# A change to a kernel

A Trainium2 kernel in Tile. Each change is traced through the code before it is run; then its result is given, and at the end why.

## The inputs

From the reference program:

~~~python
D_MODEL = 1024
BATCH = 1
SEQ = 256
DEPTH = 2
CHUNK = 64
Q_BLOCK = 128
HEAD_DIM = 64
N_HEADS_TOTAL = D_MODEL // HEAD_DIM
N_HEADS_B = N_HEADS_TOTAL // 4
N_HEADS_A = (N_HEADS_TOTAL - N_HEADS_B) // 2
N_HEADS_C = N_HEADS_TOTAL - N_HEADS_A - N_HEADS_B
DIFF_QK_DIM = HEAD_DIM // 2
DIFF_V_DIM = HEAD_DIM
WIDTH_A = N_HEADS_A * HEAD_DIM
WIDTH_B = N_HEADS_B * DIFF_V_DIM
WIDTH_C = N_HEADS_C * HEAD_DIM
B_QK_WIDTH = N_HEADS_B * 2 * DIFF_QK_DIM
D_MIX = WIDTH_A + WIDTH_B + WIDTH_C
IN_COLS = 3 * WIDTH_A + 2 * B_QK_WIDTH + WIDTH_B + 3 * WIDTH_C
LEFT_CHUNKS = 8
BAND = (LEFT_CHUNKS + 1) * CHUNK
REL_CLIP = 128
D_FF = 2816
NORM_EPS = 1e-6
NEG_INF = -1e30
FFN_RESIDUAL_WEIGHT = 0.5
kernel_name = "hybrid_chunk_causal_hymba_encoder"
_drawn_inputs = setup_inputs
def setup_inputs(seed: int = 0) -> dict:
    key = jax.random.key(seed)
    ks = jax.random.split(key, 32)
    f32 = jnp.float32
    def nrm(k, shape, scale):
        return jax.random.normal(k, shape, f32) * scale
    def gain(k, shape):
        return 1.0 + 0.05 * jax.random.normal(k, shape, f32)
    L = DEPTH
    return {
        "x": jax.random.normal(ks[0], (BATCH, SEQ, D_MODEL), f32),
        "ffn1_pre_g": gain(ks[1], (L, D_MODEL)),
        "ffn1_w_gate": nrm(ks[2], (L, D_MODEL, D_FF), D_MODEL ** -0.5),
        "ffn1_w_up": nrm(ks[3], (L, D_MODEL, D_FF), D_MODEL ** -0.5),
        "ffn1_w_down": nrm(ks[4], (L, D_FF, D_MODEL), D_FF ** -0.5),
        "ffn1_post_g": gain(ks[5], (L, D_MODEL)),
        "mix_pre_g": gain(ks[6], (L, D_MODEL)),
        "w_in": nrm(ks[7], (L, D_MODEL, IN_COLS), D_MODEL ** -0.5),
        "rel_bias": nrm(ks[8], (L, N_HEADS_A, 2 * REL_CLIP + 1), 0.2),
        "diff_lambda_q1": nrm(ks[9], (L, DIFF_QK_DIM), 0.1),
        "diff_lambda_k1": nrm(ks[10], (L, DIFF_QK_DIM), 0.1),
        "diff_lambda_q2": nrm(ks[11], (L, DIFF_QK_DIM), 0.1),
        "diff_lambda_k2": nrm(ks[12], (L, DIFF_QK_DIM), 0.1),
        "diff_subln_g": gain(ks[13], (L, DIFF_V_DIM)),
        "w_out": nrm(ks[14], (L, D_MIX, D_MODEL), D_MIX ** -0.5),
        "mix_post_g": gain(ks[15], (L, D_MODEL)),
        "ffn2_pre_g": gain(ks[16], (L, D_MODEL)),
        "ffn2_w_gate": nrm(ks[17], (L, D_MODEL, D_FF), D_MODEL ** -0.5),
        "ffn2_w_up": nrm(ks[18], (L, D_MODEL, D_FF), D_MODEL ** -0.5),
        "ffn2_w_down": nrm(ks[19], (L, D_FF, D_MODEL), D_FF ** -0.5),
        "ffn2_post_g": gain(ks[20], (L, D_MODEL)),
    }
def setup_inputs(seed=0):
    import zlib
    import numpy as np
    out = dict(_drawn_inputs(seed))
    spreads = {}
    factors = {'diff_lambda_q1': 3.978, 'diff_lambda_k1': 8.0}
    for name, (base, spread) in spreads.items():
        noise = np.random.default_rng([zlib.crc32(name.encode()), seed]).standard_normal(out[name].shape)
        drawn = base * np.exp(spread * noise) if base else spread * noise
        out[name] = __import__('jax').numpy.asarray(drawn.astype(out[name].dtype))
    for name, factor in factors.items():
        out[name] = (out[name] * factor).astype(out[name].dtype)
    return out
~~~

## The kernel

This version passes the check below. Lines that stand in the diff are not repeated here, as marked.

~~~python
import math
from contextlib import ExitStack
import concourse.bass as bass
import concourse.tile as tile
from concourse import mybir
from concourse._compat import with_exitstack
# ... lines 7 to 12 stand in the diff
P = 128
SEQ = 256
D = 1024
KT = D // P
DFF = 2816
KF = DFF // P
DEPTH = 2
CLIP = 128
NH_A, NH_B, NH_C = 6, 4, 6
QA, KA, VA = 0, 384, 768
QB, KB, VB = 1152, 1408, 1664
QC, KC, VC = 1920, 2304, 2688
YA, YB, YC = 0, 384, 640
EPS = 1e-6
NEG = -1e30
BIG = 1e30
# ... lines 29 to 42 stand in the diff
        ap, kt, n = self.src[i]
        raw = self.raw_pool.tile([P, CH], F32, tag="raw", name=f"raw{i}")
# ... lines 45 to 81 stand in the diff
    tc: tile.TileContext,
    x, f1_pre, f1_gate, f1_up, f1_down, f1_post,
    m_pre, w_in, rel_map, lq1, lk1, lq2, lk2, sub_g, w_out, m_post,
    f2_pre, f2_gate, f2_up, f2_down, f2_post,
# ... lines 86 to 91 stand in the diff
    act = ctx.enter_context(tc.tile_pool(name="act", bufs=1))
    work = ctx.enter_context(tc.tile_pool(name="work", bufs=2))
    small = ctx.enter_context(tc.tile_pool(name="small", bufs=4))
# ... lines 95 to 102 stand in the diff
    for l in range(DEPTH):
        norms += [(f1_pre, f1_post, l), (m_pre, m_post, l), (f2_pre, f2_post, l)]
    pre_tiles, post_tiles = {}, {}
    def load_pre(i):
        if i < len(norms):
            pre_tiles[i] = work.tile([P, D], F32, tag="gpre", name=f"gpre{i}", bufs=1)
            nc.gpsimd.dma_start(pre_tiles[i], row_bcast(norms[i][0], norms[i][2], D))
    def load_post(i):
# ... lines 111 to 117 stand in the diff
    nc.gpsimd.memset(mhalf, -0.5)
    stream = Stream(nc, raw_pool, split_pool)
    def rows(ap, l, k0, k1, c0, c1):
        return ap[l, k0 * P : k1 * P, c0:c1].rearrange("(k p) n -> p k n", p=P)
    def plan_ffn(gate, up, down, l):
        g = {}
        for key, ap, c0 in (("g", gate, 0), ("u", up, 0), ("g", gate, 1), ("u", up, 1)):
            for h in range(2):
                stream.add(rows(ap, l, 4 * h, 4 * h + 4, c0 * 256, c0 * 256 + 256), 4, 256)
        for f in range(4, KF, 2):
            for ap in (gate, up):
                for j in range(2):
                    c = (f + j) * P
                    stream.add(rows(ap, l, 0, KT, c, c + P), KT, P)
        for k in range(KF):
            stream.add(rows(down, l, k, k + 1, 0, D), 1, D)
    V_CUTS = ((0, 3), (3, 6), (6, 8))
    QK_TILES = (
        [c for j in range(3) for c in (QC + j * P, KC + j * P)]
# ... lines 137 to 143 stand in the diff
                stream.add(rows(w_in, l, k0, k1, c, c + 384), k1 - k0, 384)
        for h in range(2):
            stream.add(rows(w_in, l, 4 * h, 4 * h + 4, VB, VB + 256), 4, 256)
        for c in QK_TILES:
            stream.add(rows(w_in, l, 0, KT, c, c + P), KT, P)
        for k in OUT_ORDER:
            stream.add(rows(w_out, l, k, k + 1, 0, D), 1, D)
    for l in range(DEPTH):
        plan_ffn(f1_gate, f1_up, f1_down, l)
# ... lines 153 to 159 stand in the diff
    nc.gpsimd.memset(ones, 1.0)
    nc.gpsimd.memset(negmask, 0.0)
    nc.gpsimd.affine_select(out=negmask, in_=negmask, compare_op=ALU.is_gt, fill=NEG, base=0,
# ... lines 163 to 212 stand in the diff
        nc.tensor.matmul(ps, lhsT=al, rhs=bh, start=False, stop=last)
    def tokens_out(ps, xTh, xTl, chunks, t):
        k, total = 0, sum(stream.src[c][1] for c in chunks)
        ts = slice(t * P, t * P + P)
        for c in chunks:
            wh, wl = stream.get(c)
            for j in range(stream.src[c][1]):
                mm3(ps, xTh[:, k, ts], xTl[:, k, ts], wh[:, j, :], wl[:, j, :], k == 0, k == total - 1)
                k += 1
    def cols_out(ps, xTh, xTl, c):
# ... lines 223 to 272 stand in the diff
            pt = psum.tile([P, 2, P], F32, tag="rot", name=f"pth{i}_{p}_{t}")
            for j in range(2):
# ... lines 275 to 289 stand in the diff
            cc = stream.used
            pg = psum.tile([P, 2, SEQ], F32, tag="rot", name=f"pg{i}_{f}")
            for j in range(2):
# ... lines 293 to 315 stand in the diff
        nc.vector.scalar_tensor_tensor(dneg, dist, -1.0, dist, ALU.mult, ALU.min)
        for h in range(NH_B):
# ... lines 318 to 326 stand in the diff
        lv = small.tile([P, 4, 32], F32, tag="lv", name=f"lv{l}", bufs=1)
        for j, ap in enumerate((lq1, lk1, lq2, lk2)):
            nc.gpsimd.dma_start(lv[:, j, :], row_bcast(ap, l, 32))
        gsub = small.tile([P, 64], F32, tag="gsub", name=f"gsub{l}", bufs=1)
        nc.gpsimd.dma_start(gsub, row_bcast(sub_g, l, 64))
        lp = small.tile([P, 2, 32], F32, tag="lp", name=f"lp{l}", bufs=1)
        ls = small.tile([P, 4], F32, tag="ls", name=f"ls{l}", bufs=1)
        for m in range(2):
            nc.vector.tensor_mul(lp[:, m, :], lv[:, 2 * m, :], lv[:, 2 * m + 1, :])
        nc.vector.tensor_reduce(ls[:, 0:2], lp, AX.X, ALU.add)
        nc.scalar.activation(ls[:, 2:4], ls[:, 0:2], AF.Exp)
        nlam = small.tile([P, 1], F32, tag="nlam", name=f"nlam{l}", bufs=1)
# ... lines 339 to 361 stand in the diff
            cols_out(pp, xTh, xTl, stream.used)
            if f % 2 == 0:
# ... lines 364 to 370 stand in the diff
            q, k = qkT[b : b + 64, fq, :], qkT[b : b + 64, fk, :]
# ... lines 372 to 387 stand in the diff
            nc.tensor.matmul(u[:, 0:P], lhsT=tri, rhs=sp[:, 0:P], start=True, stop=True)
            nc.tensor.matmul(u[:, P:256], lhsT=tri, rhs=sp[:, P:256], start=True, stop=False)
            nc.tensor.matmul(u[:, P:256], lhsT=ones, rhs=sp[:, 256:384], start=False, stop=True)
            nc.tensor.matmul(u[:, 256:384], lhsT=tri, rhs=sp[:, 256:384], start=True, stop=True)
            nc.vector.tensor_sub(z, z, u)
            nc.scalar.activation(e, z, AF.Exp)
            yield
            o = psum.tile([P, 2, 64], F32, tag="acc", name=f"o_{nm}")
            vs = slice(YC + 64 * h, YC + 64 * h + 64)
            nc.tensor.matmul(o[:, 0, :], lhsT=e[:, 0:P], rhs=v[:, 0, vs], start=True, stop=True)
            nc.tensor.matmul(o[:, 1, :], lhsT=e[:, P:256], rhs=v[:, 0, vs], start=True, stop=False)
            nc.tensor.matmul(o[:, 1, :], lhsT=e[:, 256:384], rhs=v[:, 1, vs], start=False, stop=True)
# ... lines 400 to 406 stand in the diff
                nc.vector.tensor_reduce(st[:, t : t + 1], p[:, a:b], AX.X, ALU.max, negate=True)
                nc.scalar.activation(p[:, a:b], p[:, a:b], AF.Exp, bias=st[:, t : t + 1],
                                     accum_out=st[:, 2 + t : 3 + t])
            return p, st
        def weighted(nm, p, vs, tag):
# ... lines 412 to 418 stand in the diff
            nc.tensor.matmul(o[:, 0, :], lhsT=w[:, 0, :], rhs=v[:, 0, vs], start=True, stop=True)
            nc.tensor.matmul(o[:, 1, :], lhsT=w[:, 1, :], rhs=v[:, 0, vs], start=True, stop=False)
            nc.tensor.matmul(o[:, 1, :], lhsT=w[:, 2, :], rhs=v[:, 1, vs], start=False, stop=True)
            yield o
        def scores(nm, q, k, tag):
            s = psum.tile([P, 384], F32, tag=tag, name=f"s_{nm}")
            nc.tensor.matmul(s[:, 0:P], lhsT=q[:, 0:P], rhs=k[:, 0:P], start=True, stop=True)
            nc.tensor.matmul(s[:, P:384], lhsT=q[:, P:SEQ], rhs=k, start=True, stop=True)
            return s
        def head_b(h):
            fq, fk = 6 + 2 * (h // 2), 7 + 2 * (h // 2)
            ps = []
            for m in range(2):
                b = 64 * (h % 2) + 32 * m
                s = scores(f"b{l}_{h}_{m}", qkT[b : b + 32, fq, :], qkT[b : b + 32, fk, :], "acc")
                ps.append(soft(f"b{l}_{h}_{m}", s, alibi[:, h, :], ("ta", "tb")[m]))
            (p0, st0), (p1, st1) = ps
            ri = small.tile([P, 4], F32, tag="ri", name=f"rib{l}_{h}")
            nc.vector.reciprocal(ri[:, 0:2], st0[:, 2:4])
            nc.vector.reciprocal(ri[:, 2:4], st1[:, 2:4])
            fac = small.tile([P, 2], F32, tag="fac", name=f"fac{l}_{h}")
            nc.vector.scalar_tensor_tensor(fac, st0[:, 2:4], nlam, ri[:, 2:4], ALU.mult, ALU.mult)
            for t, (a, b) in enumerate(((0, P), (P, 384))):
                nc.vector.scalar_tensor_tensor(p0[:, a:b], p1[:, a:b], fac[:, t : t + 1], p0[:, a:b],
                                               ALU.mult, ALU.add)
            yield
            vs = slice(YB + 64 * h, YB + 64 * h + 64)
            o = None
            for o in weighted(f"b{l}_{h}", p0, vs, "acc"):
                if o is None:
                    yield
            for t in range(2):
                nc.vector.tensor_scalar(y[:, t, vs], o[:, t, :], ri[:, t : t + 1], None, ALU.mult)
            yield
# ... lines 453 to 463 stand in the diff
            nm = f"a{l}_{h}"
            fq, fk, b = 10 + 2 * (h // 2), 11 + 2 * (h // 2), 64 * (h % 2)
            s = scores(nm, qkT[b : b + 64, fq, :], qkT[b : b + 64, fk, :], "rot")
            p, st = soft(nm, s, biasA[:, h, :], "ta")
            ri = small.tile([P, 2], F32, tag="ri", name=f"ria{l}_{h}")
            nc.vector.reciprocal(ri, st[:, 2:4])
            yield
            vs = slice(YA + 64 * h, YA + 64 * h + 64)
            o = None
            for o in weighted(nm, p, vs, "rot"):
                if o is None:
                    yield
            for t in range(2):
                nc.scalar.activation(y[:, t, vs], o[:, t, :], AF.Copy, scale=ri[:, t : t + 1])
            yield
        def turn(k, yTh, yTl):
            pt = psum.tile([P, 2, P], F32, tag="rot", name=f"pty{l}_{k}")
# ... lines 481 to 540 stand in the diff
    "diff_lambda_k2", "diff_subln_g", "w_out", "mix_post_g",
    "ffn2_pre_g", "ffn2_w_gate", "ffn2_w_up", "ffn2_w_down", "ffn2_post_g",
]
_OUTS = [((1, SEQ, D), "float32")]
def kernel(**inputs):
    import numpy as _np
    import concourse.bacc as _bacc
    import concourse.tile as _tile
    from concourse import mybir as _mybir
    from concourse.bass_utils import run_bass_kernel_spmd as _run
    nc = _bacc.Bacc("TRN2", target_bir_lowering=False, num_devices=1)
    rb = _np.asarray(inputs["rel_bias"])
    dist = _np.clip(P + _np.arange(P)[:, None] - _np.arange(SEQ)[None, :], -CLIP, CLIP) + CLIP
    inputs = dict(inputs, rel_map=rb[:, :, dist].transpose(0, 2, 1, 3))
    arrays, args = {}, []
    for name in _INS:
        a = _np.ascontiguousarray(inputs[name])
        arrays[f"in_{name}_dram"] = a
        args.append(nc.dram_tensor(f"in_{name}_dram", a.shape, _mybir.dt.from_np(a.dtype), kind="ExternalInput").ap())
    for i, (shape, dtype) in enumerate(_OUTS):
        dt = _mybir.dt.from_np(_np.dtype(dtype))
        args.append(nc.dram_tensor(f"out_{i}_dram", shape, dt, kind="ExternalOutput").ap())
    with _tile.TileContext(nc) as tc:
        trunk_kernel(tc, *args)
    r = _run(nc, [arrays], core_ids=[0])
    got = tuple(r.results[0][f"out_{i}_dram"] for i in range(len(_OUTS)))
    return got[0]
~~~

## The check

Each version is built for the chip and then run in the instruction-level simulator with its race detector on. The run must end, and the outputs must be finite and agree with the reference within bounds. A version can fail by a data race, a semaphore race, a deadlock, NaN or inf, wrong values, a read of memory that it has not written, or a refusal by the build. The simulator fills memory that was never written with NaN and refuses most reads of bytes that still belong to an earlier tile. Tile gives a tile its slot at its first write; tiles of one tag take their slots in the order in which the code first writes them, while other ready work may be reordered; a deadlock over slots is found when the kernel is built.

## Change 1, to the kernel above

~~~diff
--- before.py
+++ after.py
@@ -7,6 +7,7 @@
 from concourse.masks import make_identity
 F32 = mybir.dt.float32
 F32R = mybir.dt.float32r
+BF16 = mybir.dt.bfloat16
 AF = mybir.ActivationFunctionType
 ALU = mybir.AluOpType
 AX = mybir.AxisListType
@@ -29,14 +30,15 @@
 CH = 1152
 NRAW = 4
 NSPLIT = 9
+TA = 4
 class Stream:
     def __init__(self, nc, raw_pool, split_pool):
         self.nc, self.raw_pool, self.split_pool = nc, raw_pool, split_pool
         self.src, self.raw, self.parts = [], {}, {}
-        self.loaded = self.cut = self.used = 0
+        self.loaded = self.cut = self.used = self.piece = 0
     def add(self, ap, kt, n):
         self.src.append((ap, kt, n))
-    def _load(self):
+    def load(self):
         i = self.loaded
         if i >= len(self.src):
             return
@@ -45,37 +47,35 @@
         self.nc.sync.dma_start(raw[:, : kt * n].rearrange("p (k n) -> p k n", n=n), ap)
         self.raw[i] = raw
         self.loaded += 1
-    def _cut(self):
-        i = self.cut
-        if i >= len(self.src):
-            return
-        _, kt, n = self.src[i]
-        m = kt * n
-        raw = self.raw.pop(i)
-        hi = self.split_pool.tile([P, CH], F32R, tag="whi", name=f"whi{i}")
-        lo = self.split_pool.tile([P, CH], F32R, tag="wlo", name=f"wlo{i}")
-        half = m // 2
-        for a, b in ((0, half), (half, m)):
-            self.nc.scalar.copy(hi[:, a:b], raw[:, a:b])
-            self.nc.vector.tensor_sub(lo[:, a:b], raw[:, a:b], hi.bitcast(F32)[:, a:b])
-        self.parts[i] = (
-            hi[:, :m].rearrange("p (k n) -> p k n", n=n),
-            lo[:, :m].rearrange("p (k n) -> p k n", n=n),
-        )
-        self.cut += 1
-        self._load()
-    def begin(self):
-        for _ in range(NRAW):
-            self._load()
-        for _ in range(NSPLIT):
-            self._cut()
+    def ahead(self, pieces):
+        for _ in range(pieces):
+            i = self.cut
+            if i >= len(self.src) or i >= self.used + NSPLIT:
+                return
+            _, kt, n = self.src[i]
+            m = kt * n
+            if self.piece == 0:
+                self.hi = self.split_pool.tile([P, CH], F32R, tag="whi", name=f"whi{i}")
+                self.lo = self.split_pool.tile([P, CH], F32R, tag="wlo", name=f"wlo{i}")
+            a, b = ((0, m // 2), (m // 2, m))[self.piece]
+            raw = self.raw[i]
+            self.nc.scalar.copy(self.hi[:, a:b], raw[:, a:b])
+            self.nc.vector.tensor_sub(self.lo[:, a:b], raw[:, a:b], self.hi.bitcast(F32)[:, a:b])
+            self.piece += 1
+            if self.piece == 2:
+                self.parts[i] = (
+                    self.hi[:, :m].rearrange("p (k n) -> p k n", n=n),
+                    self.lo[:, :m].rearrange("p (k n) -> p k n", n=n),
+                )
+                self.raw.pop(i)
+                self.cut, self.piece = i + 1, 0
+                self.load()
     def get(self, i):
         return self.parts[i]
     def done(self, n=1):
         for _ in range(n):
             self.parts.pop(self.used)
             self.used += 1
-            self._cut()
 @with_exitstack
 def trunk_kernel(
     ctx: ExitStack,
@@ -86,6 +86,7 @@
     out,
 ):
     nc = tc.nc
+    ctx.enter_context(tc.manual_schedule())
     const = ctx.enter_context(tc.tile_pool(name="const", bufs=1))
     raw_pool = ctx.enter_context(tc.tile_pool(name="raw_pool", bufs=NRAW))
     split_pool = ctx.enter_context(tc.tile_pool(name="split_pool", bufs=NSPLIT))
@@ -95,8 +96,8 @@
     psum = ctx.enter_context(tc.tile_pool(name="psum", bufs=4, space=bass.MemoryType.PSUM))
     xs = const.tile([P, 2, D], F32, name="xs")
     x_t = x.rearrange("b (t p) d -> (b p) t d", p=P)
-    for t in range(2):
-        nc.sync.dma_start(xs[:, t, :], x_t[:, t, :])
+    nc.sync.dma_start(xs[:, 0, :512], x_t[:, 0, :512])
+    nc.scalar.dma_start(xs[:, 0, 512:], x_t[:, 0, 512:])
     def row_bcast(ap2d, row, n):
         return ap2d[row : row + 1, :n].broadcast_to([P, n])
     norms = []
@@ -111,7 +112,9 @@
         if i < len(norms):
             post_tiles[i] = work.tile([P, D], F32, tag="gpost", name=f"gpost{i}", bufs=1)
             nc.gpsimd.dma_start(post_tiles[i], row_bcast(norms[i][1], norms[i][2], D))
-    load_pre(0)
+    pre_tiles[0] = work.tile([P, D], F32, tag="gpre", name="gpre0", bufs=1)
+    nc.scalar.dma_start(pre_tiles[0], row_bcast(f1_pre, 0, D))
+    nc.sync.dma_start(xs[:, 1, :], x_t[:, 1, :])
     ident = const.tile([P, P], F32, name="ident")
     make_identity(nc, ident)
     mhalf = const.tile([P, 4], F32, name="mhalf")
@@ -137,7 +140,7 @@
         + [c for j in range(2) for c in (QB + j * P, KB + j * P)]
         + [c for j in range(3) for c in (QA + j * P, KA + j * P)]
     )
-    OUT_ORDER = [3, 4, 5, 6, 7, 0, 1, 2]
+    OUT_ORDER = [5, 6, 7, 3, 4, 0, 1, 2]
     def plan_mix(l):
         for c in (VC, VA):
             for k0, k1 in V_CUTS:
@@ -153,7 +156,7 @@
         plan_mix(l)
         plan_ffn(f2_gate, f2_up, f2_down, l)
     for _ in range(NRAW):
-        stream._load()
+        stream.load()
     negmask = const.tile([P, P], F32, name="negmask")
     tri = const.tile([P, P], F32, name="tri")
     ones = const.tile([P, P], F32, name="ones")
@@ -163,50 +166,69 @@
                             pattern=[[1, P]], channel_multiplier=-1)
     nc.gpsimd.affine_select(out=tri, in_=ones, compare_op=ALU.is_ge, fill=0.0, base=0,
                             pattern=[[-1, P]], channel_multiplier=1)
-    def rstd_of(ss, n, width, name):
-        v = small.tile([P, 4], F32, tag="v", name=f"v_{name}")
-        nc.vector.tensor_scalar(v[:, :width], ss, 1.0 / n, EPS, ALU.mult, ALU.add)
+    def rstd_of(v, width, name):
         r = small.tile([P, 4], F32, tag="r", name=f"r_{name}")
-        nc.gpsimd.tensor_tensor(r[:, :width], v[:, :width], mhalf[:, :width], ALU.pow)
+        nc.gpsimd.tensor_tensor(r[:, :width], v, mhalf[:, :width], ALU.pow)
         return r
+    def halves_mean(ss, name):
+        v = small.tile([P, 1], F32, tag="v", name=f"v_{name}")
+        nc.vector.tensor_scalar(v, ss[:, 0:1], ss[:, 1:2], EPS, ALU.add, ALU.add)
+        return v
+    HALVES = (slice(0, 512), slice(512, 1024))
+    ROOT = 1.0 / 32.0
+    def mean_square(src, ss, h, nm):
+        junk = work.tile([P, 512], BF16, tag="junk", name=f"junk_{nm}_{h}", bufs=1)
+        nc.scalar.activation(junk, src, AF.Square, scale=ROOT, accum_out=ss[:, h : h + 1])
     def split_copy(hi, lo, src):
         nc.scalar.copy(hi, src)
         nc.vector.tensor_sub(lo, src, hi.bitcast(F32))
-    def pre_norm(i, t, xTh, xTl):
-        nm = f"pre{i}_{t}"
-        ss = small.tile([P, 4], F32, tag="ss", name=f"ss_{nm}")
-        xg = work.tile([P, D], F32, tag="xg", bufs=1, name=f"xg_{nm}")
-        for h in range(2):
-            sl = slice(h * 512, h * 512 + 512)
-            junk = work.tile([P, 512], F32, tag="junk", bufs=1, name=f"junk_{nm}_{h}")
-            nc.scalar.activation(junk, xs[:, t, sl], AF.Square, accum_out=ss[:, h : h + 1])
-            nc.vector.tensor_mul(xg[:, sl], xs[:, t, sl], pre_tiles[i][:, sl])
-        nc.vector.tensor_add(ss[:, 2:3], ss[:, 0:1], ss[:, 1:2])
-        r = rstd_of(ss[:, 2:3], D, 1, nm)
-        for h in range(2):
-            sl = slice(h * 512, h * 512 + 512)
-            nc.vector.tensor_scalar(xg[:, sl], xg[:, sl], r[:, 0:1], None, ALU.mult)
-            pt = psum.tile([P, 4, P], F32, tag="rot", name=f"pt_{nm}_{h}")
-            for k in range(4):
-                c = h * 512 + k * P
-                nc.tensor.transpose(pt[:, k, :], xg[:, c : c + P], ident)
-            split_copy(xTh[:, 4 * h : 4 * h + 4, t * P : t * P + P], xTl[:, 4 * h : 4 * h + 4, t * P : t * P + P], pt)
-    def post_norm(i, t, banks, weight):
-        nm = f"post{i}_{t}"
-        ss = small.tile([P, 4], F32, tag="ss", name=f"ss_{nm}")
-        fg = work.tile([P, D], F32, tag="fg", bufs=1, name=f"fg_{nm}")
-        for h in range(2):
-            sl = slice(h * 512, h * 512 + 512)
-            junk = work.tile([P, 512], F32, tag="junk", bufs=1, name=f"junk_{nm}_{h}")
-            nc.scalar.activation(junk, banks[h], AF.Square, accum_out=ss[:, h : h + 1])
-            nc.vector.tensor_mul(fg[:, sl], banks[h], post_tiles[i][:, sl])
-        nc.vector.tensor_add(ss[:, 2:3], ss[:, 0:1], ss[:, 1:2])
-        r = rstd_of(ss[:, 2:3], D, 1, nm)
-        if weight != 1.0:
-            nc.vector.tensor_scalar(r[:, 0:1], r[:, 0:1], weight, None, ALU.mult)
-        for h in range(2):
-            sl = slice(h * 512, h * 512 + 512)
-            nc.vector.scalar_tensor_tensor(xs[:, t, sl], fg[:, sl], r[:, 0:1], xs[:, t, sl], ALU.mult, ALU.add)
+    class Norm:
+        def __init__(self, i, t):
+            self.i, self.t, self.nm = i, t, f"{i}_{t}"
+        def post(self, banks, weight, slack=lambda k: None, last=None):
+            i, t, nm = self.i - 1, self.t, "post" + self.nm
+            ss = small.tile([P, 4], F32, tag="ss", name=f"ss_{nm}")
+            fg = work.tile([P, D], F32, tag="fg", name=f"fg_{nm}", bufs=1)
+            for h in range(2):
+                mean_square(banks[h], ss, h, nm)
+                nc.vector.scalar_tensor_tensor(fg[:, HALVES[h]], banks[h], weight, post_tiles[i][:, HALVES[h]],
+                                               ALU.mult, ALU.mult)
+            r = rstd_of(halves_mean(ss, nm), 1, nm)
+            slack(0)
+            if last is None:
+                self.begin_pre()
+            for h in range(2):
+                nc.vector.scalar_tensor_tensor(xs[:, t, HALVES[h]], fg[:, HALVES[h]], r[:, 0:1],
+                                               xs[:, t, HALVES[h]], ALU.mult, ALU.add)
+                if last is None:
+                    self.half_pre(h)
+                else:
+                    last(t, h)
+            if last is None:
+                self.end_pre()
+                slack(1)
+        def begin_pre(self):
+            self.ss = small.tile([P, 4], F32, tag="ss", name=f"sp_{self.nm}")
+            self.xg = work.tile([P, D], F32, tag="xg", name=f"xg_{self.nm}", bufs=1)
+        def half_pre(self, h):
+            t, sl = self.t, HALVES[h]
+            mean_square(xs[:, t, sl], self.ss, h, "pre" + self.nm)
+            eng = nc.gpsimd if h == 0 else nc.vector
+            eng.tensor_mul(self.xg[:, sl], xs[:, t, sl], pre_tiles[self.i][:, sl])
+        def end_pre(self):
+            self.r = rstd_of(halves_mean(self.ss, "pre" + self.nm), 1, "pre" + self.nm)
+        def turn(self, xT):
+            xTh, xTl = xT
+            t, xg = self.t, self.xg
+            nc.vector.tensor_scalar(xg[:, :512], xg[:, :512], self.r[:, 0:1], None, ALU.mult)
+            nc.scalar.activation(xg[:, 512:], xg[:, 512:], AF.Copy, scale=self.r[:, 0:1])
+            for h in range(2):
+                pt = psum.tile([P, 4, P], F32, tag="rot", name=f"pt_{self.nm}_{h}")
+                for k in range(4):
+                    c = h * 512 + k * P
+                    nc.tensor.transpose(pt[:, k, :], xg[:, c : c + P], ident)
+                split_copy(xTh[:, 4 * h : 4 * h + 4, t * P : t * P + P],
+                           xTl[:, 4 * h : 4 * h + 4, t * P : t * P + P], pt)
     def mm3(ps, ah, al, bh, bl, first, last):
         nc.tensor.matmul(ps, lhsT=ah, rhs=bh, start=first, stop=False)
         nc.tensor.matmul(ps, lhsT=ah, rhs=bl, start=False, stop=False)
@@ -223,50 +245,69 @@
         wh, wl = stream.get(c)
         for k in range(KT):
             mm3(ps, wh[:, k, :], wl[:, k, :], xTh[:, k, :], xTl[:, k, :], k == 0, k == KT - 1)
-    def down(i, c0, aTh, aTl, order, tail, weight, after):
-        n = len(order)
+    def down(i, aTh, aTl, order, tail, weight, early):
+        n, c0 = len(order), stream.used
         banks = [[psum.tile([P, 512], F32, tag="acc", name=f"acc{i}_{t}_{h}") for h in range(2)] for t in range(2)]
         def one(j, t):
             wh, wl = stream.get(c0 + j)
             k = order[j]
             ts = slice(t * P, t * P + P)
             for h in range(2):
-                sl = slice(h * 512, h * 512 + 512)
-                mm3(banks[t][h], aTh[:, k, ts], aTl[:, k, ts], wh[:, 0, sl], wl[:, 0, sl], j == 0, j == n - 1)
+                mm3(banks[t][h], aTh[:, k, ts], aTl[:, k, ts], wh[:, 0, HALVES[h]], wl[:, 0, HALVES[h]],
+                    j == 0, j == n - 1)
         for j in range(n - tail):
             one(j, 0)
             one(j, 1)
             stream.done()
+            early(j, 0)
+            stream.ahead(6)
         for j in range(n - tail, n):
             one(j, 0)
-        post_norm(i, 0, banks[0], weight)
-        after(0)
-        for j in range(n - tail, n):
+            early(j, 0)
+        if i + 1 == 3 * DEPTH:
+            def store(t, h):
+                nc.sync.dma_start(out_t[:, t, HALVES[h]], xs[:, t, HALVES[h]])
+            for t in range(2):
+                Norm(i + 1, t).post(banks[t], weight, last=store)
+                if t == 0:
+                    for j in range(n - tail, n):
+                        one(j, 1)
+                        stream.done()
+            return None
+        n0, n1 = Norm(i + 1, 0), Norm(i + 1, 1)
+        n0.post(banks[0], weight)
+        for j in range(n - tail, n - 1):
             one(j, 1)
             stream.done()
-        load_post_next = i + 1
-        post_norm(i, 1, banks[1], weight)
-        load_post(load_post_next)
-        after(1)
+        xT = new_xT(i + 1)
+        n0.turn(xT)
+        one(n - 1, 1)
+        stream.done()
+        stream.ahead(4)
+        n1.post(banks[1], weight, slack=lambda k: stream.ahead(2))
+        load_post(i + 1)
+        return xT, lambda: n1.turn(xT)
     def new_xT(i):
         return (
             act.tile([P, KT, SEQ], F32R, tag="xTh", name=f"xTh{i}"),
             act.tile([P, KT, SEQ], F32R, tag="xTl", name=f"xTl{i}"),
         )
-    def ffn(i, xT, after):
+    def ffn(i, xT, turn1):
         xTh, xTl = xT
         c = stream.used
         hTh = act.tile([P, KF, SEQ], F32R, tag="bigh", name=f"hTh{i}")
         hTl = act.tile([P, KF, SEQ], F32R, tag="bigl", name=f"hTl{i}")
         pairs = [[c, c + 1], [c + 2, c + 3], [c + 4, c + 5], [c + 6, c + 7]]
-        def token_unit(p, t):
+        def gate(p, t):
             pg = psum.tile([P, 256], F32, tag="rot", name=f"pg{i}_{p}_{t}")
             tokens_out(pg, xTh, xTl, pairs[2 * p], t)
-            sg = work.tile([P, 512], F32, tag="ta", bufs=3, name=f"sgt{i}_{p}_{t}")
+            sg = work.tile([P, 512], F32, tag="ta", bufs=TA, name=f"sgt{i}_{p}_{t}")
             nc.scalar.activation(sg[:, :256], pg, AF.Silu)
+            return sg
+        def up(sg, p, t):
             pu = psum.tile([P, 256], F32, tag="rot", name=f"pu{i}_{p}_{t}")
             tokens_out(pu, xTh, xTl, pairs[2 * p + 1], t)
-            h = work.tile([P, 512], F32, tag="tb", bufs=3, name=f"ht{i}_{p}_{t}")
+            h = work.tile([P, 512], F32, tag="tb", bufs=TA, name=f"ht{i}_{p}_{t}")
             nc.vector.tensor_mul(h[:, :256], sg[:, :256], pu)
             return h
         def token_close(h, p, t):
@@ -275,15 +316,28 @@
                 nc.tensor.transpose(pt[:, j, :], h[:, j * P : j * P + P], ident)
             split_copy(hTh[:, 2 * p : 2 * p + 2, t * P : t * P + P],
                        hTl[:, 2 * p : 2 * p + 2, t * P : t * P + P], pt)
-        h00 = token_unit(0, 0)
-        h10 = token_unit(1, 0)
+        sg00 = gate(0, 0)
+        stream.ahead(1)
+        h00 = up(sg00, 0, 0)
+        sg10 = gate(1, 0)
+        turn1()
         token_close(h00, 0, 0)
-        h01 = token_unit(0, 1)
-        stream.done(4)
+        stream.ahead(2)
+        sg01 = gate(0, 1)
+        stream.done(2)
+        stream.ahead(4)
+        h01 = up(sg01, 0, 1)
+        stream.done(2)
+        stream.ahead(4)
+        sg11 = gate(1, 1)
+        stream.done(2)
+        stream.ahead(4)
+        token_close(h01, 0, 1)
+        h10 = up(sg10, 1, 0)
+        h11 = up(sg11, 1, 1)
+        stream.done(2)
+        stream.ahead(4)
         token_close(h10, 1, 0)
-        h11 = token_unit(1, 1)
-        stream.done(4)
-        token_close(h01, 0, 1)
         load_pre(i + 1)
         closing = [(h11, 1, 1)]
         for f in range(4, KF, 2):
@@ -293,23 +347,52 @@
                 cols_out(pg[:, j, :], xTh, xTl, cc + j)
             while closing:
                 token_close(*closing.pop())
-            sg = work.tile([P, 512], F32, tag="ta", bufs=3, name=f"sg{i}_{f}")
+            sg = work.tile([P, 512], F32, tag="ta", bufs=TA, name=f"sg{i}_{f}")
             nc.scalar.activation(sg, pg.rearrange("p a b -> p (a b)"), AF.Silu)
             stream.done(2)
+            stream.ahead(6)
             pu = psum.tile([P, 2, SEQ], F32, tag="rot", name=f"pu{i}_{f}")
             for j in range(2):
                 cols_out(pu[:, j, :], xTh, xTl, cc + 2 + j)
-            h = work.tile([P, 512], F32, tag="tb", bufs=3, name=f"h{i}_{f}")
+            h = work.tile([P, 512], F32, tag="tb", bufs=TA, name=f"h{i}_{f}")
             nc.vector.tensor_mul(h, sg, pu.rearrange("p a b -> p (a b)"))
             hv = h.rearrange("p (a b) -> p a b", a=2)
             split_copy(hTh[:, f : f + 2, :], hTl[:, f : f + 2, :], hv)
             stream.done(2)
-        down(i, stream.used, hTh, hTl, list(range(KF)), 6, 0.5, after)
-    def mix(i, l, xT, after):
+            stream.ahead(6)
+        return down(i, hTh, hTl, list(range(KF)), 6, 0.5, lambda j, k: None)
+    def mix(i, l, xT, turn1):
         xTh, xTl = xT
         lam_init = 0.8 - 0.6 * math.exp(-0.3 * l)
         big = act.tile([P, KF, SEQ], F32, tag="bigh", name=f"big{l}")
         qkT = big[:, :16, :]
+        vyb = act.tile([P, 4 * D + NH_A * SEQ], F32, tag="bigl", name=f"vyb{l}")
+        v = vyb[:, : 2 * D].rearrange("p (t d) -> p t d", t=2)
+        y = vyb[:, 2 * D : 4 * D].rearrange("p (t d) -> p t d", t=2)
+        c = stream.used
+        vgroups = [(YC, [c, c + 1, c + 2], 384, "acc"), (YA, [c + 3, c + 4, c + 5], 384, "acc"),
+                   (YB, [c + 6, c + 7], 256, "rot")]
+        def values(g, t):
+            y0, chunks, n, tag = vgroups[g]
+            pv = psum.tile([P, 512], F32, tag=tag, name=f"pv{l}_{g}_{t}")
+            tokens_out(pv[:, :n], xTh, xTl, chunks, t)
+            (nc.scalar.copy if g != 1 else nc.vector.tensor_copy)(v[:, t, y0 : y0 + n], pv[:, :n])
+        values(0, 0)
+        stream.ahead(2)
+        values(1, 0)
+        turn1()
+        stream.ahead(2)
+        nc.scalar.preload_act_table_set("natural_log_exp_and_others")
+        values(0, 1)
+        stream.done(3)
+        stream.ahead(6)
+        values(1, 1)
+        stream.done(3)
+        stream.ahead(6)
+        values(2, 0)
+        values(2, 1)
+        stream.done(2)
+        stream.ahead(6)
         alibi, dist, dneg = big[:, 16 : 16 + NH_B, :], big[:, 20, :], big[:, 21, :]
         nc.gpsimd.iota(dist, pattern=[[-1, SEQ]], base=P, channel_multiplier=1,
                        allow_small_or_imprecise_dtypes=True)
@@ -318,9 +401,6 @@
             slope = 2.0 ** (-8.0 * (h + 1) / NH_B)
             nc.gpsimd.tensor_scalar(out=alibi[:, h, :], in0=dneg, scalar1=slope, scalar2=None, op0=ALU.mult)
         nc.gpsimd.memset(alibi[0:64, :, 192:256], NEG)
-        vyb = act.tile([P, 4 * D + NH_A * SEQ], F32, tag="bigl", name=f"vyb{l}")
-        v = vyb[:, : 2 * D].rearrange("p (t d) -> p t d", t=2)
-        y = vyb[:, 2 * D : 4 * D].rearrange("p (t d) -> p t d", t=2)
         biasA = vyb[:, 4 * D :].rearrange("p (h s) -> p h s", h=NH_A)
         nc.gpsimd.dma_start(biasA, rel_map[l])
         nc.gpsimd.memset(biasA[0:64, :, 192:256], NEG)
@@ -339,23 +419,6 @@
         nc.vector.tensor_sub(nlam, ls[:, 3:4], ls[:, 2:3])
         nc.vector.tensor_scalar(nlam, nlam, -lam_init, None, ALU.add)
         nc.vector.tensor_scalar(gsub, gsub, 1.0 - lam_init, None, ALU.mult)
-        c = stream.used
-        vgroups = [(YC, [c, c + 1, c + 2], 384, "acc"), (YA, [c + 3, c + 4, c + 5], 384, "acc"),
-                   (YB, [c + 6, c + 7], 256, "rot")]
-        def values(g, t):
-            y0, chunks, n, tag = vgroups[g]
-            pv = psum.tile([P, 512], F32, tag=tag, name=f"pv{l}_{g}_{t}")
-            tokens_out(pv[:, :n], xTh, xTl, chunks, t)
-            (nc.scalar.copy if g != 1 else nc.vector.tensor_copy)(v[:, t, y0 : y0 + n], pv[:, :n])
-        values(0, 0)
-        values(1, 0)
-        values(0, 1)
-        stream.done(3)
-        values(1, 1)
-        stream.done(3)
-        values(2, 0)
-        values(2, 1)
-        stream.done(2)
         load_pre(i + 1)
         def project(f):
             pp = psum.tile([P, SEQ], F32, tag="rot", name=f"pp{l}_{f}")
@@ -364,7 +427,6 @@
                 nc.scalar.activation(qkT[:, f, :], pp, AF.Copy, scale=(32 ** -0.5 if 6 <= f < 10 else 0.125))
             else:
                 nc.scalar.copy(qkT[:, f, :], pp)
-            stream.done()
         def head_c(h):
             nm = f"c{l}_{h}"
             fq, fk, b = 2 * (h // 2), 2 * (h // 2) + 1, 64 * (h % 2)
@@ -372,16 +434,16 @@
             s = psum.tile([P, 384], F32, tag="acc", name=f"s_{nm}")
             nc.tensor.matmul(s[:, 0:256], lhsT=k[:, 0:P], rhs=q, start=True, stop=True)
             nc.tensor.matmul(s[:, 256:384], lhsT=k[:, P:SEQ], rhs=q[:, P:SEQ], start=True, stop=True)
-            z = work.tile([P, 512], F32, tag="ta", bufs=3, name=f"z_{nm}")[:, :384]
+            z = work.tile([P, 512], F32, tag="ta", bufs=TA, name=f"z_{nm}")[:, :384]
             zv = z.rearrange("p (a b) -> p a b", b=P)
             sv = s.rearrange("p (a b) -> p a b", b=P)
             nc.vector.tensor_add(zv[:, 0:3:2, :], sv[:, 0:3:2, :], negmask.unsqueeze(1).broadcast_to([P, 2, P]))
             nc.vector.tensor_copy(zv[:, 1, :], sv[:, 1, :])
-            e = work.tile([P, 512], F32, tag="tb", bufs=3, name=f"e_{nm}")[:, :384]
+            e = work.tile([P, 512], F32, tag="tb", bufs=TA, name=f"e_{nm}")[:, :384]
             nc.scalar.activation(e, z, AF.Abs)
             nc.scalar.activation(e, e, AF.Exp, scale=-1.0)
             nc.scalar.activation(e, e, AF.Ln, bias=1.0)
-            sp = work.tile([P, 512], F32, tag="tc", name=f"sp_{nm}")[:, :384]
+            sp = work.tile([P, 512], F32, tag="tc", bufs=2, name=f"sp_{nm}")[:, :384]
             nc.vector.scalar_tensor_tensor(sp, z, 0.0, e, ALU.max, ALU.add)
             yield
             u = psum.tile([P, 384], F32, tag="acc", name=f"u_{nm}")
@@ -400,7 +462,7 @@
             nc.scalar.copy(y[:, :, vs], o)
             yield
         def soft(nm, s, bias, tag):
-            p = work.tile([P, 512], F32, tag=tag, bufs=3, name=f"p_{nm}")[:, :384]
+            p = work.tile([P, 512], F32, tag=tag, bufs=TA, name=f"p_{nm}")[:, :384]
             st = small.tile([P, 4], F32, tag="st" + tag, name=f"st_{nm}")
             for t, (a, b) in enumerate(((0, P), (P, 384))):
                 nc.vector.tensor_add(p[:, a:b], s[:, a:b], bias[:, SEQ - (b - a) : SEQ])
@@ -412,7 +474,7 @@
             pT = psum.tile([P, 3, P], F32, tag=tag, name=f"pT_{nm}")
             for j in range(3):
                 nc.tensor.transpose(pT[:, j, :], p[:, j * P : j * P + P], ident)
-            w = work.tile([P, 4, P], F32, tag="tc", name=f"wT_{nm}")[:, :3, :]
+            w = work.tile([P, 4, P], F32, tag="tc", bufs=2, name=f"wT_{nm}")[:, :3, :]
             nc.scalar.copy(w, pT)
             yield
             o = psum.tile([P, 2, 64], F32, tag=tag, name=f"o_{nm}")
@@ -453,11 +515,12 @@
         def subnorm():
             for t in range(2):
                 yb = y[:, t, YB : YB + 256].rearrange("p (h d) -> p h d", h=NH_B)
-                sq = work.tile([P, 2 * NH_B, 64], F32, tag="ta", bufs=3, name=f"sq{l}_{t}")[:, :NH_B, :]
+                sq = work.tile([P, 2 * NH_B, 64], F32, tag="ta", bufs=TA, name=f"sq{l}_{t}")[:, :NH_B, :]
                 nc.vector.tensor_mul(sq, yb, yb)
                 ss = small.tile([P, 4], F32, tag="ss", name=f"sb{l}_{t}")
                 nc.vector.tensor_reduce(ss, sq, AX.X, ALU.add)
-                r = rstd_of(ss, 64, 4, f"sub{l}_{t}")
+                nc.vector.tensor_scalar(ss, ss, 1.0 / 64, EPS, ALU.mult, ALU.add)
+                r = rstd_of(ss, 4, f"sub{l}_{t}")
                 nc.vector.tensor_mul(sq, yb, r.unsqueeze(2).broadcast_to([P, NH_B, 64]))
                 nc.vector.tensor_mul(yb, sq, gsub.unsqueeze(1).broadcast_to([P, NH_B, 64]))
         def head_a(h):
@@ -481,60 +544,63 @@
             for t in range(2):
                 nc.tensor.transpose(pt[:, t, :], y[:, t, k * P : k * P + P], ident)
             split_copy(yTh[:, k, :], yTl[:, k, :], pt.rearrange("p a b -> p (a b)"))
-        live = []
-        def pump(n=1):
-            for _ in range(n):
-                for g in list(live):
-                    try:
-                        next(g)
-                    except StopIteration:
-                        live.remove(g)
-        def drain():
-            while live:
-                pump()
+        heads = [head_c(h) for h in range(NH_C)] + [head_b(h) for h in range(NH_B)] + [head_a(h) for h in range(NH_A)]
+        steps = {}
+        for n, (kind, h) in enumerate([("c", h) for h in range(NH_C)] + [("b", h) for h in range(NH_B)]
+                                      + [("a", h) for h in range(NH_A)]):
+            for k, gap in enumerate((0, 2, 3) if kind != "b" else (0, 3, 4)):
+                steps.setdefault(2 + n + gap, []).append((k, n))
+        def slot(f):
+            for k, n in sorted(steps.get(f, []), reverse=True):
+                next(heads[n])
+            if f == 2 + NH_C + NH_B + 4:
+                subnorm()
         for f in range(16):
             project(f)
-            pump()
-            if f in (1, 3, 5):
-                live.extend([head_c(f - 1), head_c(f)])
-            elif f in (7, 9):
-                live.extend([head_b(f - 7), head_b(f - 6)])
-            elif f in (11, 13, 15):
-                live.extend([head_a(f - 11), head_a(f - 10)])
-            if f == 13:
-                subnorm()
-        pump()
-        yTh = act.tile([P, KT, SEQ], F32R, tag="xTh", name=f"yTh{l}")
-        yTl = act.tile([P, KT, SEQ], F32R, tag="xTl", name=f"yTl{l}")
-        for k in OUT_ORDER[:5]:
-            turn(k, yTh, yTl)
-        drain()
-        for k in OUT_ORDER[5:]:
-            turn(k, yTh, yTl)
-        down(i, stream.used, yTh, yTl, OUT_ORDER, 5, 1.0, after)
+            slot(f)
+            stream.done()
+            stream.ahead(6)
+        yTh, yTl = new_xT(f"y{l}")
+        turn(5, yTh, yTl)
+        slot(16)
+        def early(j, k):
+            if j == 0:
+                slot(17)
+                turn(6, yTh, yTl)
+            elif j == 1:
+                slot(18)
+                turn(7, yTh, yTl)
+                turn(3, yTh, yTl)
+            elif j == 2:
+                slot(19)
+                turn(4, yTh, yTl)
+                turn(0, yTh, yTl)
+            elif j == 3:
+                slot(20)
+                turn(1, yTh, yTl)
+            elif j == 4:
+                turn(2, yTh, yTl)
+                nc.scalar.preload_act_table_set("silu_and_others")
+        return down(i, yTh, yTl, OUT_ORDER, 5, 1.0, early)
+    out_t = out.rearrange("b (t p) d -> (b p) t d", p=P)
+    nc.scalar.preload_act_table_set("silu_and_others")
+    first = [Norm(0, t) for t in range(2)]
+    cur = new_xT(0)
+    for t in range(2):
+        first[t].begin_pre()
+        for h in range(2):
+            first[t].half_pre(h)
+        first[t].end_pre()
+        if t == 0:
+            first[t].turn(cur)
+            stream.ahead(4)
+    stream.ahead(8)
     load_post(0)
-    xT = new_xT(0)
-    for t in range(2):
-        pre_norm(0, t, *xT)
-    for _ in range(NSPLIT):
-        stream._cut()
-    out_t = out.rearrange("b (t p) d -> (b p) t d", p=P)
-    cur = xT
+    turn1 = lambda: first[1].turn(cur)
     for i in range(3 * DEPTH):
-        if i + 1 < 3 * DEPTH:
-            nxt = {}
-            def after(t, i=i, nxt=nxt):
-                if not nxt:
-                    nxt["x"] = new_xT(i + 1)
-                pre_norm(i + 1, t, *nxt["x"])
-        else:
-            def after(t):
-                nc.sync.dma_start(out_t[:, t, :], xs[:, t, :])
-        if i % 3 == 1:
-            mix(i, i // 3, cur, after)
-        else:
-            ffn(i, cur, after)
-        cur = nxt.get("x")
+        after = mix(i, i // 3, cur, turn1) if i % 3 == 1 else ffn(i, cur, turn1)
+        if after is not None:
+            cur, turn1 = after
 _INS = [
     "x", "ffn1_pre_g", "ffn1_w_gate", "ffn1_w_up", "ffn1_w_down", "ffn1_post_g",
     "mix_pre_g", "w_in", "rel_map", "diff_lambda_q1", "diff_lambda_k1", "diff_lambda_q2",
~~~

### Trace

1. Hunks in order.
- `BF16` and `TA = 4` are added; tags "ta" and "tb" go from 3 to 4 slots.
- `Stream`: `done` no longer cuts; `ahead(pieces)` cuts half a chunk per piece, bounded by `used + NSPLIT`. Tags raw (4), whi and wlo (9).
- `tc.manual_schedule()` is entered.
- Loads of `xs` and `gpre0` are split over the sync and scalar queues.
- `OUT_ORDER` becomes [5,6,7,3,4,0,1,2].
- The norms become class `Norm`; tags xg, fg, junk (`bufs=1`), ss, v, r (4).
- `down` gains `early`, and returns a deferred `turn` for token tile 1. PSUM tag acc.
- `ffn` and `mix` prologues are reordered; table preloads are added.
- Heads are driven by `slot(f)`; slots 17 to 20 run inside `down`.
- The main loop passes `turn1`.

2. Does `stream.get` meet an uncut chunk in the first ffn? Start: `ahead(4)` and `ahead(8)` give cut=6. `gate(0,0)` uses chunks 0,1; `ahead(1)` cuts half of 6; `up` uses 2,3; `gate(1,0)` uses 4,5; `ahead(2)` gives cut=7 plus one piece. Then used=2, cut=9.5; used=4, cut=11.5; used=6, cut=13.5; `up(sg10,1,0)` needs 6,7, both present; used=8, cut=15.5. The f loop consumes 2 chunks per `ahead(6)`, which cuts up to 3, so the cut reaches `used + 9`. Every `get` is served.

3. Later phases. In `down` the last `ahead(6)` gives cut = c0+(n-tail)+9. For ffn that is next-phase chunk 3; `ahead(4)` and two `slack` calls make it 7. `mix` needs chunks 0 to 5 before its first `done`, and `ahead(2)` twice brings the cut to 9. For mix's `down` (n=8, tail=5) the cut is c0+12, next chunk 4, then 8. The bound `i >= self.used + NSPLIT` means slot reuse waits on chunk i-9, whose matmuls are already issued.

4. Is the xg slot taken twice at start? `first[0].turn(cur)` is issued before `first[1].begin_pre()`. In `down`, `n0.turn(xT)` precedes `n1.post`, and `n1.turn` runs as `turn1()` before the next `n0.post`. The single slot alternates cleanly. `load_pre(i + 1)` comes after the last read of `pre_tiles[i]` in `half_pre`.

5. Norm arithmetic. `scale=ROOT` gives (x/32)², so each half sums to its share of sum/1024, and `halves_mean` adds both plus EPS. The weight moves into `fg`, while `mean_square` reads the unweighted bank; the product matches the old code. The gpsimd `tensor_mul` has SBUF operands only.

6. The head schedule. Head n has steps at slots 2+n+gap. Kind c and a use gaps 0,2,3; kind b uses 0,3,4.
- c0 to c5 (n=0..5): first steps at 2..7, needing projections up to 1, 3, 5; all issued.
- b0 to b3 (n=6..9): first steps at 8..11, needing 7 and 9; last steps at 12..15.
- a0 to a5 (n=10..15): first steps at 12..17, second at 14..19, last at 15..20. a4 needs projections 14,15, issued before slot 16.
- `subnorm` runs at slot 16, after b3 ends at 15 and before `turn(3)`.

7. Are `turn(k)` reads written? k=5,6,7 read y columns 640 upward, heads c, done by slot 10. k=0 needs a0,a1 (slots 15,16); k=1 needs a2,a3 (17,18); k=2 needs a4,a5 (19,20) and runs at j=4, after `slot(20)` at j=3. `one(j, ·)` uses order[j]: k=6 is turned at j=0, 7 and 3 at j=1, 4 and 0 at j=2, 1 at j=3, 2 at j=4; each precedes its use. No unwritten read.

8. `new_xT(f"y{l}")` takes the single xTh slot after `project(15)`, its last reader. `new_xT(i + 1)` is written by `n0.turn`, then `one(n - 1, 1)` reads `aTh`. For ffn, `aTh` is `hTh`, tag bigh, so there is no conflict. For mix, `aTh` is `yTh`, made by `new_xT`, tag "xTh", in `act` with `bufs=1`. This needs following.

9. Follow mix's `down`, i=1, n=8, tail=5.
- `for j in range(n - tail, n - 1)` issues `one(j, 1)` for j=3..6.
- `n0.turn(xT)`: two rounds h=0,1, each four transposes into a "rot" tile `pt`, then `split_copy(xTh[...], xTl[...], pt)`. The first copy is the first write of `xTh2`; it needs the one slot, held by `yTh0` until all its readers finish.
- `one(7, 1)` reads `yTh0[:, 2, 128:256]` and is written after `n0.turn`.
The copy waits on the matmuls of `one(7,1)`. Do those wait on the copy? On the tensor engine they follow the eight transposes. The transposes need only `xg` and two of the four rot slots; they do not wait on the copies. The matmuls need `yTh0`, `yTl0`, chunk c0+7 and the acc bank. Chunk c0+7 was cut long before (step 3), and `turn(2)` was issued at j=4. All scalar and vector work they depend on is queued ahead of the blocked copy.

10. Are two rot slots free then? The earlier rot tiles are `pty` tiles and the a heads' tiles, whose readers were all issued earlier. So the transposes run, `one(7,1)` runs, `yTh0` is released, and the copies proceed. On per-engine in-order queues there is no cycle. What `manual_schedule` does when one instruction lacks a slot is not printed, and the Trainium skill does not say; the printed lines alone form no cycle.

11. PSUM acc slots. `down` holds all four acc tiles from j=0. Slots 17 to 20 run only a heads, which pass "rot" to `scores` and `weighted`. The last acc user, b3's `o`, is read at slot 15. During slots 2 to 15, `s`, `u`, `o` and `pT` are each read in the step that writes them, so none is held across a yield. At mix start `values` takes acc after the banks are read in `n1.post`.

12. Work tags. "ta" holds z or p from step 0 to step 1. For c heads z lives two slots; step 1 is issued before step 0 by the reverse sort. b heads live three slots: at slot 11 b0 is consumed first, leaving b1,b2,b3. At slot 12 b1 ends, leaving b2,b3,a0; at most 4. "tc" (`bufs=2`): `sp` of c_n lives from slot 2+n to 4+n; at slot 4 c0's step 1 frees it before c2 writes, so two are live. At slot 11: w of b0 until 12; slot 12 frees it before w b1. At slot 14, order is step 2 of b2, then step 1 of a0 and b3: two live. At 15 both are consumed first. "stta" (4): `st` is last read in step 0. "ri" (4 slots) lives to step 2: at slot 12 b0 ends, leaving b1,b2,b3,a0, exactly four. Slot 13 frees b1 before a1 writes, slot 14 frees b2 before a2; slot 15 frees two.

13. ffn prologue: sg00, sg10, sg01, sg11 take four "ta" slots; h00, h01, h10, h11 four "tb" slots. `gate(0,1)` follows `turn1()`. SBUF grows by 2×2 KiB for ta and tb, less 1 KiB for the bf16 junk; the total cannot be formed from the printed lines.

14. Weighing. No unwritten read, arithmetic change or slot overflow was found; ri and tc sit exactly at their limits. The riskiest new access is the write of `xTh2` in `n0.turn(xT)` ahead of `one(n - 1, 1)`, the last reader of `yTh` in the same single slot; it closes because the matmuls of `one(n - 1, 1)` depend on nothing queued behind that copy. A build-time slot deadlock there is the main remaining risk, SBUF space the next. The forecast is a pass.

Verdict before the run: it passes the check (chance of passing: 50 in 100).

### Result

The version was refused by the build.

~~~text
ValueError: Not enough space for pool "small" with 1.9375 kb per partition, max_allocated=0 in MemoryType.SB. There was 1.8125 kb per partition left
  Pool allocated at kernel.py:95
  line 630, in kernel: trunk_kernel(tc, *args)
~~~

## Trying a fix

Pool `small` asks for 1.9375 KiB per partition (1984 bytes) and 1.8125 KiB (1856) is left, so 128 bytes are missing. With each buffer rounded up to 32 bytes, `v`, `r`, `ss`, `stta`, `sttb`, `ri` and `fac` take 4 × 32 each, and `lv`, `gsub`, `lp`, `ls`, `nlam` take 1088: exactly 1984. That request is unchanged. `TA = 4` adds two 2048-byte slots in `work`, and the bf16 `junk` returns 1024, so 3072 more bytes go to `work` first. A repair must free at least 128 bytes. `ri` needs its four slots, but `v` and `r` never have two live values, and `fac` lives inside one step of `head_b`. Trimming these keeps the deeper `ta` and `tb`.

~~~diff
--- before.py
+++ after.py
@@ -168,9 +168,9 @@
                             pattern=[[-1, P]], channel_multiplier=1)
     def rstd_of(v, width, name):
-        r = small.tile([P, 4], F32, tag="r", name=f"r_{name}")
+        r = small.tile([P, 4], F32, tag="r", name=f"r_{name}", bufs=2)
         nc.gpsimd.tensor_tensor(r[:, :width], v, mhalf[:, :width], ALU.pow)
         return r
     def halves_mean(ss, name):
-        v = small.tile([P, 1], F32, tag="v", name=f"v_{name}")
+        v = small.tile([P, 1], F32, tag="v", name=f"v_{name}", bufs=2)
         nc.vector.tensor_scalar(v, ss[:, 0:1], ss[:, 1:2], EPS, ALU.add, ALU.add)
         return v
@@ -499,5 +499,5 @@
             nc.vector.reciprocal(ri[:, 0:2], st0[:, 2:4])
             nc.vector.reciprocal(ri[:, 2:4], st1[:, 2:4])
-            fac = small.tile([P, 2], F32, tag="fac", name=f"fac{l}_{h}")
+            fac = small.tile([P, 2], F32, tag="fac", name=f"fac{l}_{h}", bufs=2)
             nc.vector.scalar_tensor_tensor(fac, st0[:, 2:4], nlam, ri[:, 2:4], ALU.mult, ALU.mult)
             for t, (a, b) in enumerate(((0, P), (P, 384))):
~~~

Three tags at two buffers free 3 × 64 = 192 bytes, so `small` asks for 1792 of the 1856 left. Each value is last read before the second next tile of its tag is written, so two slots cannot block. The build stopped before scheduling, so a slot deadlock may be hidden: `n0.turn(xT)` writes the new `xTh` ahead of `one(n - 1, 1)`, the last reader of `yTh`. Per-engine queues would get past it; a pass is somewhat more likely than not. Chance of passing: 62 in 100.

The patched version passed the check.

The run confirms that the smaller `small` pool fits and that no slot deadlock or race was hidden behind the refusal; the patched version was not run on a chip. The patch cures the fault, giving up only buffering depth in `v`, `r` and `fac`, with 64 bytes to spare. Any two of the three `bufs=2` edits would free exactly 128 bytes; no such pair was tested. `ss` is another tag that could be trimmed.

## Why change 1 failed

All SBUF pools open at the same time must together fit one partition's budget, as the build's message enforces. The Trainium skill, "SBUF — State Buffer", gives about 208 KiB usable (212992 bytes). The other pools of the failing version sum to 210976 bytes, so the message implies a limit of 212832; the 160 bytes between are likely a reserve or an unprinted allocation. Before the change, the kernel had 2944 bytes spare after `small`.

On a chip. The build refuses this version, so no program exists and nothing reaches a chip.

The trace in hindsight. Step 13 went wrong: "the total cannot be formed from the printed lines". Its growth of 3 KiB was right, but the shapes needed for the total are not missing. `CH`, `NRAW`, `NSPLIT` and the tags, shapes and `bufs` of `const`, `act`, `work` and `small` are printed, and with the raw and split pools they give 212960 bytes. That is 32 bytes under a limit stated only approximately, so the space refusal belonged first in step 14, which ranked it behind a slot deadlock.

That deadlock, over the write of `xTh2` ahead of `one(n - 1, 1)`, is no fault: the patched version keeps those lines and passes. The chunk counts of steps 2 and 3 and the slot counts of step 12 hold on recount.

To carry over. When a change raises `bufs` on an SBUF tag, enlarges a tile or adds one, add up every pool open at the same time in bytes per partition, padded small tiles included. A total within a few hundred bytes of the approximate 208 KiB is too close to call from that figure: here 212960 bytes were refused and the patched version's 212768 passed.
